# A change to a kernel

A Trainium2 kernel in raw Bass. Each change is traced through the code before it is run; then its result is given, and at the end why.

## The inputs

From the reference program:

~~~python
D_MODEL = 2048
BATCH = 1
SEQ = 256
DEPTH = 1
MEM_LEN = 256
MEM_HEADS = 4
MEM_HEAD_DIM = D_MODEL // MEM_HEADS
BLOCK_Q = 128
SB_HEADS = 8
SB_HEAD_DIM = D_MODEL // 16
SB_WIDTH = SB_HEADS * SB_HEAD_DIM
DIFF_HEADS = 8
DIFF_V_DIM = D_MODEL // 16
DIFF_QK_DIM = DIFF_V_DIM // 2
DIFF_Q_WIDTH = DIFF_HEADS * 2 * DIFF_QK_DIM
DIFF_WIDTH = DIFF_HEADS * DIFF_V_DIM
MIX_WIDTH = SB_WIDTH + DIFF_WIDTH
IN_SPLITS = (SB_WIDTH, SB_WIDTH, SB_WIDTH, DIFF_Q_WIDTH, DIFF_Q_WIDTH, DIFF_WIDTH)
IN_WIDTH = sum(IN_SPLITS)
ROPE_DIM = DIFF_QK_DIM // 4
ROPE_THETA = 500000.0
PEER_HEADS = 8
N_KEYS = 128
N_EXPERTS = N_KEYS * N_KEYS
PEER_TOPK = 16
PEER_QUERY_DIM = 256
PEER_HALF = PEER_QUERY_DIM // 2
PEER_TOKEN_BLOCK = 128
LN_EPS = 1e-5
RMS_EPS = 1e-6
DEEPNORM_ALPHA = (2 * DEPTH) ** 0.25
DEEPNORM_BETA = (8 * DEPTH) ** -0.25
kernel_name = "hybrid_stickbreak_diffattn_peer_deepnorm"
_drawn_inputs = setup_inputs
def setup_inputs(seed: int = 0) -> dict:
    key = jax.random.key(seed)
    ks = jax.random.split(key, 24)
    f32 = jnp.float32
    beta = DEEPNORM_BETA
    nrm = lambda k, shape: jax.random.normal(k, shape, dtype=f32)
    col_scale = jnp.concatenate([jnp.ones((2 * SB_WIDTH,), f32), beta * jnp.ones((SB_WIDTH,), f32),
                                 jnp.ones((2 * DIFF_Q_WIDTH,), f32), beta * jnp.ones((DIFF_WIDTH,), f32)])
    mkv_scale = jnp.concatenate([jnp.ones((D_MODEL,), f32), beta * jnp.ones((D_MODEL,), f32)])
    return {
        "x": nrm(ks[0], (BATCH, SEQ, D_MODEL)),
        "mem": nrm(ks[1], (BATCH, MEM_LEN, D_MODEL)),
        "w_in": nrm(ks[2], (DEPTH, D_MODEL, IN_WIDTH)) * (D_MODEL ** -0.5) * col_scale,
        "sb_norm_gain": 1.0 + 0.02 * nrm(ks[3], (DEPTH, SB_HEADS, SB_HEAD_DIM)),
        "df_lambda": 0.1 * nrm(ks[4], (DEPTH, 4, DIFF_QK_DIM)),
        "df_subln_gain": 1.0 + 0.02 * nrm(ks[5], (DEPTH, DIFF_V_DIM)),
        "w_o": nrm(ks[6], (DEPTH, MIX_WIDTH, D_MODEL)) * (MIX_WIDTH ** -0.5) * beta,
        "ln1_gain": 1.0 + 0.02 * nrm(ks[7], (DEPTH, D_MODEL)),
        "ln1_bias": 0.02 * nrm(ks[8], (DEPTH, D_MODEL)),
        "w_mq": nrm(ks[9], (DEPTH, D_MODEL, D_MODEL)) * (D_MODEL ** -0.5),
        "w_mkv": nrm(ks[10], (DEPTH, D_MODEL, 2 * D_MODEL)) * (D_MODEL ** -0.5) * mkv_scale,
        "w_mo": nrm(ks[11], (DEPTH, D_MODEL, D_MODEL)) * (D_MODEL ** -0.5) * beta,
        "ln2_gain": 1.0 + 0.02 * nrm(ks[12], (DEPTH, D_MODEL)),
        "ln2_bias": 0.02 * nrm(ks[13], (DEPTH, D_MODEL)),
        "w_pq": nrm(ks[14], (DEPTH, D_MODEL, PEER_HEADS * PEER_QUERY_DIM)) * (D_MODEL ** -0.5),
        "peer_sub_keys": nrm(ks[15], (DEPTH, 2, N_KEYS, PEER_HALF)) * (PEER_HALF ** -0.5),
        "peer_u": nrm(ks[16], (DEPTH, N_EXPERTS, D_MODEL)) * (D_MODEL ** -0.5),
        "peer_v": nrm(ks[17], (DEPTH, N_EXPERTS, D_MODEL)) * beta,
        "ln3_gain": 1.0 + 0.02 * nrm(ks[18], (DEPTH, D_MODEL)),
        "ln3_bias": 0.02 * nrm(ks[19], (DEPTH, D_MODEL)),
    }
def setup_inputs(seed=0):
    import zlib
    import numpy as np
    out = dict(_drawn_inputs(seed))
    spreads = {}
    factors = {'df_lambda': 3.234,
     'ln3_gain': 23.036,
     'ln3_bias': 23.541,
     'df_subln_gain': 2.676,
     'sb_norm_gain': 2.927}
    for name, (base, spread) in spreads.items():
        noise = np.random.default_rng([zlib.crc32(name.encode()), seed]).standard_normal(out[name].shape)
        drawn = base * np.exp(spread * noise) if base else spread * noise
        out[name] = __import__('jax').numpy.asarray(drawn.astype(out[name].dtype))
    for name, factor in factors.items():
        out[name] = (out[name] * factor).astype(out[name].dtype)
    return out
~~~

## The kernel

This version passes the check below. Parts that the changes do not touch are left out, as marked.

~~~python
import math
from collections import namedtuple
from contextlib import ExitStack
import concourse.bass as bass
from concourse import mybir
F32 = mybir.dt.float32
F32R = mybir.dt.float32r
U32 = mybir.dt.uint32
ALU = mybir.AluOpType
ACT = mybir.ActivationFunctionType
AX_X = mybir.AxisListType.X
P = 128
BANK = 512
# ... lines 14 to 21 left out
        self.eng, self.sem, self.base, self.n = eng, sem, 0, 0
# ... lines 23 to 33 left out
def layer_program(nc, x, mem, w_in, sb_gain, df_lambda, df_gain, w_o, ln1_g, ln1_b, w_mq, w_mkv,
                  w_mo, ln2_g, ln2_b, w_pq, sub_keys, peer_u, peer_v, ln3_g, ln3_b, rope, out):
    D = x.shape[2]
    NT = x.shape[1] // P
    T = NT * P
    KB = D // P
    SK = 2
    NS = KB // SK
    NP = D // BANK
# ... lines 43 to 50 left out
    MB = KB // MH
    SB_SCALE, DF_SCALE, M_SCALE = DH ** -0.5, QD ** -0.5, (D // MH) ** -0.5
    assert (P, T, KB, NP) == (DH, 2 * P, 16, 4) and NKEY == P and PH == SBH == 8
# ... lines 54 to 61 left out
    with ExitStack() as ctx:
        def sb(name, cols, dt=F32):
            return ctx.enter_context(nc.sbuf_tensor(name, [P, cols], dt))
        def sem(name):
            return ctx.enter_context(nc.semaphore(name))
        RC = NT * D
        RAW, SPLIT = 8, 4
        SC = SK * BANK
        base = -(-nc.sbuf_base // 32) * 32
        TEMPS = 5632
        MASKS = 3 * P + T
        arena = sb("arena", 7 * RC + (RAW + 2 * SPLIT) * SC + TEMPS + MASKS + SBW)
        def at(name, col, cols, dt=F32):
            return nc.alloc_sbuf_tensor_at(name, [P, cols], dt, offset=base + 4 * col)
        RING = (RAW + 2 * SPLIT) * SC
# ... lines 77 to 83 stand in the diff
        ta = at("temps", TA, TEMPS)
        ta_parts = at("temp_parts", TA, TEMPS, F32R)
        sbg = at("sb_gains", TA + TEMPS, SBW)
        masks = at("masks", TA + TEMPS + SBW, MASKS)
        before, neg_after, neg_ones = [masks[:, n * P:(n + 1) * P] for n in range(3)]
        causal = masks[:, 3 * P:3 * P + T]
        split_ring = at("split_ring", RAW * SC, 2 * SPLIT * SC, F32R)
        def blocks(r):
            return r[:, :].rearrange("p (k t) -> p k t", k=KB)
        def rows(r):
            return r[:, :].rearrange("p (t n) -> p t n", t=NT)
        def parts(hi, lo):
            return [[r[:, k * T:(k + 1) * T] for k in range(KB)] for r in (hi, lo)]
        def mixed_rest(k):
            kind, b, hh = k // SBH, k % SBH // 2, k % 2
            c = kind * D + hh * SBW + b * T
            return p3[:, c:c + T]
        xT = memT = parts(p0, p4)
# ... lines 102 to 109 stand in the diff
        z1 = x1 = rows(r2)
        df_qk = rows(r3)
        gain_bias = [[r[:, n * D:(n + 1) * D] for n in range(2)] for r in (ta, r4)]
        x_in, mkT, x2 = rows(r5), blocks(r5), rows(r5)
        mem_in, mem_turned = r6[:, :], r5[:, :]
        mv, key_scores = rows(r6), rows(r6)
        def slots(r, n, first=0):
            return [r[:, (first + s) * SC:(first + s + 1) * SC] for s in range(n)]
        raw, w_hi, w_lo = slots(ring, RAW), slots(split_ring, SPLIT), slots(split_ring, SPLIT, SPLIT)
        UW = KB // 2 * P
# ... lines 120 to 132 left out
        u_raw = [at(f"u_raw{s}", HOME[5] + s * UW, UW) for s in range(US)]
        u_t = [at(f"u_turned{s}", HOME[5] + (US + s) * UW, UW) for s in range(US)]
        u_lo = [at(f"u_lo{s}", HOME[5] + (US + s) * UW, UW, F32R) for s in range(US)]
        u_hi = [at(f"u_hi{s}", HOME[5] + (2 * US + s) * UW, UW, F32R) for s in range(US)]
# ... lines 137 to 141 left out
        r0_end, r1_end, r5_end = HOME[0] + RC, HOME[1] + RC, HOME[5] + RC
        v_raw = [at("v_raw0", HOME[0] + 2 * HALF, HALF), at("v_raw1", HOME[5] + HALF, HALF),
                 at("v_raw2", HOME[5], HALF), at("v_raw3", HOME[1] + 2 * HALF, HALF)]
        v_hi = [at("v_hi0", HOME[5] + 2 * HALF, HALF, F32R), at("v_hi1", HOME[3] + 2 * HALF, HALF, F32R)]
        v_lo = [at("v_lo0", TA + TEMPS + SBW // 2, HALF, F32R), at("v_lo1", HOME[3] + 3 * HALF, HALF, F32R)]
# ... lines 147 to 151 left out
        out_t = [[at("first_out_t0", r0_end - HALF, HALF), at("first_out_t1", r1_end - HALF, HALF)],
                 [at(f"second_out_t{n}", 5 * RC + n * HALF, HALF) for n in range(2)]]
        out_turned = at("out_turned", 2 * RC, 2 * HALF)
        dumped = at("dumped", 5 * RC + 2 * HALF, HALF)
        x2_back, y_out = rows(at("x2_back", 0, RC)), rows(at("y_out", RC, RC))
        ends = at("last_gain_bias", 2 * RC, 2 * D)
# ... lines 158 to 160 left out
        held_hi, held_lo = [[at(f"held_{n}{j}", 3 * RC + (2 * j + m) * HALF, HALF, F32R) for j in range(HELD_V)]
# ... lines 162 to 208 left out
        tk_first, tk_last = search_temps(r4, 0), search_temps(r0, 0)
# ... lines 210 to 222 left out
        ps = ctx.enter_context(nc.psum_tensor("ps", [P, 8, BANK], F32))
        def bank(b, n=1):
            return ps[:, b:b + n, :].rearrange("p b c -> p (b c)")
        x_landed = [sem(f"x_landed{q}") for q in range(NP)]
        mem_landed, small_landed = sem("mem_landed"), sem("small_landed")
        w_landed = [sem(f"w_landed{s}") for s in range(RAW)]
        hi_ready, lo_ready, w_used = sem("hi_ready"), sem("lo_ready"), sem("w_used")
        first_half_done = sem("first_half_done")
        pool_step, dve_step, act_step = sem("pool_step"), sem("dve_step"), sem("act_step")
# ... lines 232 to 238 stand in the diff
        e_ready, sp_ready = sem("e_ready"), sem("sp_ready")
        s_ready, stick_ready = sem("s_ready"), sem("stick_ready")
        smax_ready, p_ready, wexp_in, wexp_out = sem("smax_ready"), sem("p_ready"), sem("wexp_in"), sem("wexp_out")
        w_ready, pw_ready = sem("w_ready"), sem("pw_ready")
        o_ready, pT_ready, pT_copied = sem("o_ready"), sem("pT_ready"), sem("pT_copied")
        ss_ready, ms_ready, rms_ready, o_normed = sem("ss_ready"), sem("ms_ready"), sem("rms_ready"), sem("o_normed")
        do_ready, oT_ready, oT_hi, oT_copied = sem("do_ready"), sem("oT_ready"), sem("oT_hi"), sem("oT_copied")
# ... lines 246 to 273 left out
        PS = 2 * NS
        IN_PAIRS = w_in.shape[2] // (2 * BANK)
        MKV0 = IN_PAIRS
        MEM_PANELS = w_mkv.shape[2] // BANK - 1
        WO_AT = 2 * MKV0 + MEM_PANELS
        MV_AT = WO_AT + NP
        MQ0 = (MV_AT + 1) // 2
        MO0 = MQ0 + NP // 2
        PQ0 = MO0 + NP // 2
        BODIES = SBH // 2
        CREDIT = 2
# ... lines 285 to 290 left out
        def _(sp):
            def load_x(qs):
                for q in qs:
                    cols = slice(q * BANK, (q + 1) * BANK)
                    sp.dma_start(x_in[:, :, cols], x_rows[:, :, cols]).then_inc(x_landed[q], 16)
            def load_pair(w, i, pair, first=False):
                for j in range(PS):
                    if not (first and j < RAW):
                        sp.wait_ge(lo_ready, pair * PS + (j + 1 - RAW))
                    cols = w[0][:, bass.ds(i * 2 * BANK + (j // NS) * BANK, BANK)]
                    src = cols.rearrange("(s k p) n -> s p k n", s=NS, p=P)[j % NS]
                    dst = raw[j % RAW].rearrange("p (k n) -> p k n", k=SK)
# ... lines 303 to 305 left out
            def load_panel(w, q, at):
                for j in range(NS):
                    sp.wait_ge(lo_ready, at * NS + (j + 1 - RAW))
                    src = w[0][:, q * BANK:(q + 1) * BANK].rearrange("(s k p) n -> s p k n", s=NS, p=P)[j]
                    sp.dma_start(raw[j].rearrange("p (k n) -> p k n", k=SK), src).then_inc(w_landed[j], 16)
            def load_panel_by_quarters(w, cols, at):
                rows_of = w[0].rearrange("(q k s) n -> q s k n", q=4, k=KB)
                for j in range(NS):
                    sp.wait_ge(lo_ready, at * NS + (j + 1 - RAW))
                    for q in range(4):
                        dst = raw[j][32 * q:32 * q + 32, :].rearrange("p (k n) -> p k n", k=SK)
                        sp.dma_start(dst, rows_of[q][:, SK * j:SK * j + SK, cols]).then_inc(w_landed[j], 16)
# ... lines 318 to 324 left out
            with sp.Fori(0, MEM_PANELS) as i:
                load_panel_by_quarters(w_mkv, bass.ds(i * BANK, BANK), i + 2 * MKV0)
            for q in range(NP):
                load_panel(w_o, q, WO_AT + q)
            load_panel_by_quarters(w_mkv, slice(MEM_PANELS * BANK, (MEM_PANELS + 1) * BANK), MV_AT)
            for w, first_pair in ((w_mq, MQ0), (w_mo, MO0)):
                with sp.Fori(0, w.shape[2] // (2 * BANK)) as i:
                    load_pair(w, i, i + first_pair)
            def load_query_weights(pair, js):
                rows_of = w_pq[0].rearrange("(m q k s) n -> m q s k n", m=2, q=4, k=KB // 2)
                for j in js:
                    sp.wait_ge(lo_ready, (PQ0 + pair) * PS + (j + 1 - RAW))
                    m, k = j % NS // 4, SK * (j % 4)
                    cols = slice((2 * pair + j // NS) * BANK, (2 * pair + j // NS + 1) * BANK)
                    for q in range(4):
                        dst = raw[j % RAW][32 * q:32 * q + 32, :].rearrange("p (k n) -> p k n", k=SK)
                        sp.dma_start(dst, rows_of[m][q][:, k:k + SK, cols]).then_inc(w_landed[j % RAW], 16)
# ... lines 342 to 406 left out
            for n, (t, first, end) in enumerate(stores):
                cols = slice(first * BANK, end * BANK)
# ... lines 409 to 412 left out
        def _(pe):
# ... lines 414 to 421 left out
            def part_products(kind, w, parts_of, nth, b0, opens=False, closes=False):
                for k in range(SK):
                    kk = nth * SK + k
                    first, last = kk == 0 and opens, kk == KB - 1 and closes
                    for nb in range(NT if kind == "rows" else 4):
                        for n, a in enumerate(parts_of):
                            if kind == "rows":
                                m = nc.tensor.matmul(ps[:, b0 + nb, :], a[kk][:, nb * P:(nb + 1) * P],
                                                     w[:, k * BANK:(k + 1) * BANK], start=first and n == 0, stop=last)
                            else:
                                m = nc.tensor.matmul(ps[:, b0 + nb // 2, (nb % 2) * T:(nb % 2 + 1) * T],
                                                     w[:, k * BANK + nb * P:k * BANK + (nb + 1) * P], a[kk],
                                                     start=first and nb % 2 == 0 and n == 0, stop=last and nb % 2 == 1,
                                                     skip_group_check=True)
                return m
            def slices(kind, js, pair, acts, par, spare):
                b0 = 2 * par
                for j in js:
                    if j % NS == 0:
                        pe.wait_ge(proj_taken, pair * 2 + j // NS + CREDIT - spare)
                    pe.wait_ge(hi_ready, pair * PS + j + 1)
                    part_products(kind, w_hi[j % SPLIT], acts, j % NS, b0, opens=True)
                    pe.wait_ge(lo_ready, pair * PS + j + 1)
                    m = part_products(kind, w_lo[j % SPLIT], acts[:1], j % NS, b0, closes=True)
                    m.then_inc(w_used, 1)
            def joined_slices(js, pair, b0):
                for j in js:
                    if j % NS == 0:
                        pe.wait_ge(proj_taken, pair * 2 + j // NS + CREDIT - 1)
                    pe.wait_ge(hi_ready, pair * PS + j + 1)
                    for k in range(SK):
                        kk = j % NS * SK + k
                        for nb in range(4):
                            nc.tensor.matmul(ps[:, b0 + nb, :].rearrange("p (m t) -> p m t", m=2),
                                             w_hi[j % SPLIT][:, k * BANK + nb * P:k * BANK + (nb + 1) * P],
                                             x_lo_hi[:, :, kk * T:(kk + 1) * T], start=kk == 0, stop=False,
                                             skip_group_check=True)
                    pe.wait_ge(lo_ready, pair * PS + j + 1)
                    for k in range(SK):
                        kk = j % NS * SK + k
                        for nb in range(4):
                            m = nc.tensor.matmul(ps[:, b0 + nb, T:2 * T],
# ... lines 464 to 469 stand in the diff
                b0 = 2 * par
                pair, end = at // 2, at % 2 * NS + NS
                ends = range(end - apart, end)
                slices("rows", range(end - NS, end - apart), pair, acts, par, 1)
                for t in range(NT):
                    for j in ends:
                        if t == 0:
                            pe.wait_ge(lo_ready, pair * PS + j + 1)
                        hi, lo = w_hi[j % SPLIT], w_lo[j % SPLIT]
                        for k in range(SK):
                            kk = j % NS * SK + k
                            a_hi, a_lo = acts[0][kk], acts[1][kk]
                            for n, (a, w) in enumerate(((a_hi, hi), (a_hi, lo), (a_lo, hi))):
                                m = nc.tensor.matmul(ps[:, b0 + t, :], a[:, t * P:(t + 1) * P],
                                                     w[:, k * BANK:(k + 1) * BANK], start=False,
                                                     stop=kk == KB - 1 and n == 2)
                        if t == NT - 1:
                            m.then_inc(w_used, 1)
                    if t == 0:
                        m.then_inc(first_half_done, 1)
            def panel(kind, s, pair, acts, flip=0):
                slices(kind, range(s * NS, (s + 1) * NS), pair, acts, s ^ flip, 1)
            def section(kind, first_pair, pairs, acts, flip=0):
                with pe.Fori(first_pair, first_pair + pairs) as pair:
                    for s in range(2):
                        panel(kind, s, pair, acts, flip)
            def rest_of_pair(pair, acts):
                slices("cols", range(4, NS), pair, acts, 0, 1)
                panel("cols", 1, pair, acts)
# ... lines 499 to 515 left out
            joined_slices(range(NS, PS), 0, 4)
# ... lines 517 to 519 left out
            panel("rows", 0, IN_PAIRS - 1, xT, flip=1)
            panel("rows", 1, IN_PAIRS - 1, xT, flip=1)
            def memory_slices(first, end):
                for m in range(first, end):
                    slices("cols" if m // NS < NP else "rows", [m % PS], MKV0 + m // PS, memT, 0, 0)
            def attention_body(b, chunks):
                pe.wait_ge(k_staged, b + 1)
                pe.wait_ge(oT_copied, b * 2 - 1 + CREDIT)
                pe.wait_ge(proj_taken, 2 * MKV0 - 1 + CREDIT)
# ... lines 529 to 535 left out
                pe.wait_ge(pT_copied, b * 2 + CREDIT)
# ... lines 537 to 546 left out
                pe.wait_ge(o_normed, b * 2 + CREDIT)
                pe.wait_ge(oT_copied, b * 2 + CREDIT)
# ... lines 549 to 559 left out
                for hh in range(2):
                    pe.wait_ge(sp_ready, b * 2 + hh + 1)
                    nc.tensor.matmul(ps[:, 2 + hh, 0:ZC], neg_after[:, :], sp_z[hh], start=True, stop=False,
                                     skip_group_check=True)
                    nc.tensor.matmul(ps[:, 2 + hh, P:T], neg_ones[:, :], sp_z[hh][:, T:ZC], start=False, stop=True,
                                     skip_group_check=True).then_inc(stick_ready, 1)
# ... lines 566 to 582 left out
                for hh in range(2):
                    pe.wait_ge(pT_copied, b * 2 + hh + 1 + CREDIT)
# ... lines 585 to 592 left out
                pe.wait_ge(o_normed, b * 2 + 1 + CREDIT)
# ... lines 594 to 597 left out
                pe.wait_ge(o_normed, b * 2 + 2 + CREDIT)
# ... lines 599 to 604 left out
            pe.wait_ge(oT_copied, 2 * BODIES + CREDIT)
# ... lines 606 to 613 left out
            def turn_norm(src, nth, done, pair, acts, lead, turned_before=0):
# ... lines 615 to 619 left out
                for g in range(8):
                    if g == 0:
                        pe.wait_ge(proj_taken, pair * 2 - 1 + CREDIT)
                    pe.wait_ge(turned_hi, nth + g + 1)
                    pe.wait_ge(hi_ready, pair * PS + g + 1)
                    part_products("cols", w_hi[g % SPLIT], acts[:1], g, 0, opens=True)
                    if lead == 1 and g < 7:
                        turn_group(g + 1)
                    pe.wait_ge(lo_ready, pair * PS + g + 1)
                    part_products("cols", w_lo[g % SPLIT], acts[:1], g, 0)
                    pe.wait_ge(turned_taken, nth + g + 1)
                    m = part_products("cols", w_hi[g % SPLIT], acts[1:], g, 0, closes=True)
                    m.then_inc(w_used, 1)
# ... lines 633 to 639 stand in the diff
                for t in range(NT):
                    for kb in range(MB):
                        m = nc.tensor.matmul(ps[:, 4 + h, t * T:(t + 1) * T], cqT[:, h * MB + kb, t * P:(t + 1) * P],
                                             mkT[:, h * MB + kb, :], start=kb == 0, stop=kb == MB - 1)
                m.then_inc(cs_ready, 1)
            def turn_shares(h):
                pe.wait_ge(cn_ready, h + 1)
                if h == 0:
                    pe.wait_ge(proj_taken, 2 * MO0 - 1 + CREDIT)
# ... lines 649 to 670 left out
            for g in range(KB // 2):
# ... lines 672 to 674 left out
            for pair in range(MO0, MO0 + NP // 2):
                for s in range(2):
# ... lines 677 to 680 left out
                    elif pair < MO0 + NP // 2 - 1 or s == 0:
                        panel("rows", s, pair, coT, flip=1)
# ... lines 683 to 688 left out
            keep_clock(6, p1, 11, BANK)
            pe.wait_ge(keysT_copied, 1)
            turn_norm(x2, 24, 8, PQ0, x2T, lead=1)
            def key_products(pair, s):
                pe.wait_ge(proj_taken, pair * 2 + s + 1 + CREDIT)
                pe.wait_ge(ks_copied, pair * 2 + s - 2 * PQ0 + CREDIT - 1)
# ... lines 695 to 707 left out
            def split_unit(i, h, slot, b):
                def half_sums(u, halves, done):
                    for k in range(KB // 2):
                        kk = h * (KB // 2) + k
                        for n in halves:
                            m = nc.tensor.matmul(ps[:, b, 0:ET], u[:, k * P:(k + 1) * P], x2T[n][kk][:, 0:ET],
                                                 start=not done and kk == 0 and n == 0, stop=done and kk == KB - 1)
# ... lines 715 to 740 left out
            def hi_tile(slot, e, b, tile, start=False):
                return nc.tensor.matmul(ps[:, tile, 0:PAIR], v_hi[slot][:, tile * P:(tile + 1) * P],
                                        e_pair[e][:, b * PAIR:(b + 1) * PAIR], start=start, stop=False,
                                        skip_group_check=True)
            def lo_tile(slot, e, b, tile):
                return nc.tensor.matmul(ps[:, tile, 0:ET], v_lo[slot][:, tile * P:(tile + 1) * P],
                                        e_pair[e][:, b * PAIR:b * PAIR + ET], start=False, stop=False,
                                        skip_group_check=True)
# ... lines 749 to 811 left out
            def held_products(t, q, j, start):
                e_at = slice(t * P, (t + 1) * P)
                hi, lo = [r[j][:, q * BANK:(q + 1) * BANK] for r in (held_hi, held_lo)]
                for n, (e, v) in enumerate(((held_e_hi, hi), (held_e_hi, lo), (held_e_lo, hi))):
                    nc.tensor.matmul(ps[:, 2 * t + q, :], e[:, j, e_at], v, start=start and n == 0, stop=False,
                                     skip_group_check=True)
            def add_turned(t, q):
                for k in range(4):
                    tile = out_t[1][q][:, k * OUT_T + t * P:k * OUT_T + (t + 1) * P]
                    m = nc.tensor.matmul(ps[:, 2 * t + q, k * P:(k + 1) * P], tile, ident[:, :], start=False, stop=False,
                                         skip_group_check=True)
# ... lines 823 to 838 left out
        def _(act):
            steps = Steps(act, act_step)
            act.sem_inc(proj_taken, CREDIT)
            act.sem_inc(ks_copied, CREDIT)
            act.sem_inc(oT_copied, CREDIT)
            act.sem_inc(gelu_ready, HELD)
            act.sem_inc(pT_copied, CREDIT)
            def copy_turned(dst, nth, groups):
                for g in groups:
                    act.wait_ge(turned, nth + g + 1)
                    nc.scalar.activation(dst[:, g * 2 * T:(g + 1) * 2 * T], ps[:, 4 + (nth + g) % 4, :],
                                         ACT.Copy).then_inc(turned_hi, 1)
            def copy_memory(g):
                act.wait_ge(turned, 16)
                act.wait_ge(w_used, (2 * IN_PAIRS - 1) * NS + g + 1)
                nc.scalar.activation(p0[:, g * 2 * T:(g + 1) * 2 * T], mem_turned[:, g * 2 * T:(g + 1) * 2 * T],
                                     ACT.Copy).then_inc(turned_hi, 1)
# ... lines 856 to 862 left out
            def split_hi(pair, js, start=False):
                for j in js:
# ... lines 865 to 868 left out
                    if not start:
                        act.wait_ge(w_used, pair * PS + (j + 1 - SPLIT))
                    nc.scalar.activation(w_hi[j % SPLIT], raw[j % RAW], ACT.Copy).then_inc(hi_ready, 1)
            def take(kind, dst, col, pair, s, b0):
                act.wait_ge(w_used, pair * PS + (s + 1) * NS)
                if kind == "rows":
                    nc.scalar.activation(dst[:, :, bass.ds(col, BANK)], ps[:, b0:b0 + 2, :],
                                         ACT.Copy).then_inc(proj_taken, 1)
                else:
                    nc.scalar.activation(dst[:, bass.ds(col, 2 * BANK)], bank(b0, 2), ACT.Copy).then_inc(proj_taken, 1)
            def split_pair(pair, take_panel=lambda s: None, first=4):
                for s in range(2):
                    split_hi(pair, range(first if s == 0 else 12, 11 + 8 * s))
                    take_panel(s)
                    split_hi(pair, [11 + 8 * s])
            def section(kind, dst, first_pair, pairs, width=BANK):
                with act.Fori(0, pairs) as i:
                    split_pair(i + first_pair,
                               lambda s: take(kind, dst, (i * 2 + s) * width, i + first_pair, s, 2 - 2 * s))
# ... lines 888 to 901 left out
            for pair in range(2):
# ... lines 903 to 905 left out
                for s in range(2):
                    split_hi(pair, range(4 + 8 * s if pair + s else 8, 11 + 8 * s))
                    act.wait_ge(w_used, pair * PS + (s + 1) * NS)
                    nc.scalar.activation(qk_tiles(2 * pair + s), ps[:, 4 * s:4 * s + 4, 0:T], ACT.Copy).then_inc(qk_copied, 1)
# ... lines 910 to 914 left out
            take("rows", df_v, 0, last, 0, 2)
# ... lines 916 to 921 left out
            take("rows", df_v, BANK, last, 1, 0)
            copy_memory(7)
            split_hi(last, [19])
            def memory_ahead(first, end):
                for m in range(first, end):
                    if (m + 1) % NS == 0:
                        q = m // NS
                        kind, dst, col = ("cols", r5, q * 2 * BANK) if q < NP else ("rows", mv, (q - NP) * BANK)
                        take(kind, dst, col, MKV0 + q // 2, q % 2, 0)
                    split_hi(MKV0 + m // PS, [m % PS + 4])
            def attention_body(b, chunks):
                for hh in range(2):
                    act.wait_ge(dfT_ready, b * 2 + hh + 1)
                    nc.scalar.activation(dfT[hh], ps[:, 4 + hh, :], ACT.Copy).then_inc(dfT_copied, 1)
                middle = (chunks[0] + chunks[1]) // 2
                for hh in range(2):
                    act.wait_ge(z_ready, b * 2 + hh + 1)
                    for dst, src, func, scale in ((e_z[hh], ps[:, 2 + hh, 0:ZC], ACT.Copy, SB_SCALE),
# ... lines 940 to 963 left out
                for hh in range(2):
                    act.wait_ge(pT_ready, b * 2 + hh + 1)
                    nc.scalar.activation(pT[hh], ps[:, 4 + hh, 0:ZC], ACT.Copy).then_inc(pT_copied, 1)
# ... lines 967 to 973 left out
                nc.scalar.activation(p1[:, bass.ds(b * 2 * T, 2 * T)], ps[:, 2, :], ACT.Copy).then_inc(oT_hi, 1)
                memory_ahead(chunks[3], chunks[4])
                act.wait_ge(oT_ready, b * 2 + 2)
                nc.scalar.activation(p1[:, bass.ds(b * 2 * T + SBH * T, 2 * T)], ps[:, 7, :],
                                     ACT.Copy).then_inc(oT_hi, 1)
# ... lines 979 to 982 left out
            for at in range(WO_AT, MV_AT):
                split_hi(at // 2, range(at % 2 * NS + 4, at % 2 * NS + NS + 4))
            split_hi(MV_AT // 2, range(MV_AT % 2 * NS + 4, MV_AT % 2 * NS + 10))
            copy_turned(p1, 16, [0])
            split_hi(MQ0, [2])
            copy_turned(p1, 16, [1])
            act.wait_ge(proj_taken, MV_AT + CREDIT)
# ... lines 990 to 998 stand in the diff
                    n = 2 * h + t
                    m = nc.scalar.activation(c_p[:, h, t, :], ps[:, 4 + h, t * T:(t + 1) * T], ACT.Exp,
                                             bias=nmx[:, n:n + 1], scale=M_SCALE, accum_out=dsum[:, n:n + 1])
                m.then_inc(cp_ready, 1)
            def copy_shares(h):
                act.wait_ge(cT_ready, h + 1)
                nc.scalar.activation(c_pT[:, h, :, :], ps[:, h, :].rearrange("p (m q) -> p m q", m=NT),
                                     ACT.Copy).then_inc(cT_copied, 1)
# ... lines 1007 to 1012 left out
            for g in range(KB // 2):
                act.wait_ge(co_ready, g + 1)
                nc.scalar.activation(p1[:, g * 2 * T:(g + 1) * 2 * T], ps[:, 4 + g % 4, :], ACT.Copy)\
                    .then_inc(co_hi, 1)
            for pair in range(MO0, MO0 + NP // 2):
                split_pair(pair)
            act.wait_ge(keysT_ready, 1)
            nc.scalar.activation(keysT[:, :], ps[:, 7, 0:2 * NKEY], ACT.Copy).then_inc(keysT_copied, 1)
            copy_turned_norm(24, PQ0)
            def copy_scores(n, tk, panels=NP):
                act.wait_ge(ks_copied, panels + CREDIT)
                nc.scalar.activation(tk.sc, r6[:, bass.ds(n * 2 * NKEY, 2 * NKEY)], ACT.Copy).then_inc(sc_ready, 1)
            def gate_exps(n, tk):
                act.wait_ge(top_ready, n + 1)
                nc.scalar.activation(tk.ntop, tk.top[:, 0:1], ACT.Copy, scale=-1.0).then_inc(ntop_ready, 1)
                act.wait_ge(ntop_ready, n + 1)
                nc.scalar.activation(tk.top, tk.top, ACT.Exp, bias=tk.ntop, accum_out=tk.gsum).then_inc(gexp_ready, 1)
            def gate_shares(n, tk):
                act.wait_ge(gexp_ready, n + 1)
                act.wait_ge(gsum_ready, n + 1)
                nc.scalar.activation(gate_all[:, bass.ds(n * TOPK, TOPK)], tk.top, ACT.Copy, scale=tk.gsum).then_inc(gate_ready, 1)
            def unit_hi(u, slot):
                act.wait_ge(u_turned, u + 1)
                nc.scalar.activation(u_hi[slot][:, :], u_t[slot][:, :], ACT.Copy).then_inc(u_hi_ready, 1)
            for i in range(NP // 2):
                def take_scores(s):
                    act.wait_ge(ks_ready, i * 2 + s + 1)
                    nc.scalar.activation(key_scores[:, :, bass.ds((i * 2 + s) * BANK, BANK)],
                                         ps[:, 4 + 2 * s:6 + 2 * s, :], ACT.Copy).then_inc(ks_copied, 1)
                def take_queries(s):
                    act.wait_ge(w_used, (PQ0 + i) * PS + (s + 1) * NS)
                    if s == 0:
                        act.wait_ge(ks_copied, i * 2 + CREDIT)
                    nc.scalar.activation(pq_st[s].rearrange("p b t -> p (b t)"), bank(2 * s, 2),
                                         ACT.Copy).then_inc(proj_taken, 1)
                if i == 0:
                    split_hi(PQ0, range(8, 11))
                    take_queries(0)
# ... lines 1051 to 1057 left out
                    take_queries(1)
# ... lines 1059 to 1062 left out
                else:
# ... lines 1064 to 1066 left out
                    take_queries(0)
# ... lines 1068 to 1076 left out
                    take_queries(1)
# ... lines 1078 to 1100 left out
            def expert_parts(col, pair, scaled=None):
                if scaled is not None:
                    act.wait_ge(e_scaled, scaled)
                nc.scalar.activation(e_hi[pair % 2], by_block(E[:, bass.ds(col, PAIR)]), ACT.Copy).then_inc(e_hi_ready, 1)
            def v_part(n, landed, slot, used=None):
# ... lines 1106 to 1108 left out
                nc.scalar.activation(v_hi[n % 2][:, :], v_raw[slot][:, :], ACT.Copy).then_inc(v_hi_ready, 1)
# ... lines 1110 to 1117 left out
            def copy_tiles(h, tiles):
                for tile in tiles:
# ... lines 1120 to 1124 left out
                    nc.scalar.activation(dst, ps[:, tile, ET:PAIR], ACT.Copy).then_inc(tile_copied, 1)
# ... lines 1126 to 1151 left out
            def held_expert_parts(p):
                first = (PASS_PAIRS - HELD_V // 2 + p) * PAIR
                nc.scalar.activation(held_e_hi[:, 2 * p:2 * p + 2, 0:ET],
                                     E[:, first:first + PAIR].rearrange("p (b t) -> p b t", b=2),
                                     ACT.Copy).then_inc(e_hi_ready, 1)
            def held_v_part(j):
                act.wait_ge(v_landed[j], HALVES // 4 * 16)
                nc.scalar.activation(held_hi[j][:, :], v_raw[j][:, :], ACT.Copy).then_inc(v_hi_ready, 1)
# ... lines 1160 to 1171 left out
            nc.scalar.activation(dumped[:, :], y_out[:, 0, 0:HALF], ACT.Copy, accum_out=row_sums[:, 0:1]).then_inc(sum_done, 1)
# ... lines 1173 to 1181 left out
        def _(pool):
            steps = Steps(pool, pool_step)
            pool.sem_inc(o_normed, CREDIT)
# ... lines 1185 to 1207 left out
            for n in range(P * T // ZW):
                pool.wait_ge(w_used, 5 * n + 4)
# ... lines 1210 to 1228 left out
            pool.wait_ge(proj_taken, 2 * MKV0 - 2 + CREDIT)
# ... lines 1230 to 1234 left out
            pool.wait_ge(w_used, WO_AT * NS)
# ... lines 1236 to 1265 left out
            for n in range(NT * PH):
# ... lines 1267 to 1271 left out
                for j in range(n * TOPK, (n + 1) * TOPK):
                    pool.indirect_dma_start(gates_by_one, bass.IndirectOffsetOnAxis(ap=idx_all[:, j:j + 1], axis=0),
                                            gate_all[:, j:j + 1], None, compute_op=ALU.add).then_inc(g_added, 16)
# ... lines 1275 to 1331 left out
            pool.dma_start(x2_back[P - PICKED:P, 1, :], line_sum[0:PICKED, :], accum_op=ALU.add).then_inc(line_folded, 16)
# ... lines 1333 to 1336 left out
        def _(dve):
# ... lines 1338 to 1347 left out
            def split_lo(pair, js):
                for j in js:
                    dve.wait_ge(hi_ready, pair * PS + j + 1)
                    nc.vector.tensor_tensor(w_lo[j % SPLIT], raw[j % RAW], w_hi[j % SPLIT].bitcast(F32),
                                            ALU.subtract).then_inc(lo_ready, 1)
# ... lines 1353 to 1361 left out
            def add_qk(n):
                dve.wait_ge(qk_copied, n + 1)
                nc.vector.tensor_tensor(qk_tiles(n), qk_tiles(n), ps[:, 4 * (n % 2):4 * (n % 2) + 4, T:2 * T],
                                        ALU.add).then_inc(proj_taken, 1)
# ... lines 1366 to 1398 left out
            dve.wait_ge(proj_taken, 10 + CREDIT)
# ... lines 1400 to 1424 left out
            def rms_norm(b, nth, src_bank, sums, root, gain_of, dst):
                dve.wait_ge(ss_ready, nth)
                nc.vector.tensor_scalar(sums, sums, 1.0 / DH, RMS_EPS, ALU.mult, ALU.add).then_inc(ms_ready, 1)
# ... lines 1428 to 1436 left out
            def attention_body(b, chunks):
# ... lines 1438 to 1459 left out
                for hh in range(2):
                    dve.wait_ge(stick_ready, b * 2 + hh + 1)
                    nc.vector.tensor_tensor(e_z[hh], e_z[hh], ps[:, 2 + hh, 0:ZC], ALU.add).then_inc(wexp_in, 1)
# ... lines 1463 to 1469 left out
                for hh in range(2):
                    p2 = (s_t0[:, 2 * hh + 1, :], s_t1[hh][:, 1, :])
                    p1 = (s_t0[:, 2 * hh, :], s_t1[hh][:, 0, :])
# ... lines 1473 to 1497 left out
            def residual(z, x_old, at):
                for q in range(NP if at == WO_AT else NP - 1):
# ... lines 1500 to 1503 left out
                    if q == NP - 1:
# ... lines 1505 to 1509 left out
                        dve.wait_ge(w_used, pair * PS + (s + 1) * NS)
                        nc.vector.scalar_tensor_tensor(out=z[:, 1, cols], in0=x_old[:, 1, cols], scalar=ALPHA,
                                                       in1=ps[:, b0 + 1, :], op0=ALU.mult, op1=ALU.add).then_inc(proj_taken, 1)
                        split_lo(MV_AT // 2, [MV_AT % 2 * NS + 2])
                        dve.wait_ge(proj_taken, at + q + 1 + CREDIT)
                        steps.did(nc.vector.bn_stats(stats[:, 1, q, :], z[:, 1, cols]))
                        split_lo(MV_AT // 2, [MV_AT % 2 * NS + 3])
                        continue
                    dve.wait_ge(w_used, pair * PS + (s + 1) * NS)
                    for t in range(NT):
                        m = nc.vector.scalar_tensor_tensor(out=z[:, t, cols], in0=x_old[:, t, cols], scalar=ALPHA,
                                                           in1=ps[:, b0 + t, :], op0=ALU.mult, op1=ALU.add)
                        if t == NT - 1:
                            m.then_inc(proj_taken, 1)
                        else:
                            steps.did(m)
                    if q < NP - 1:
                        split_lo(pair, [11 + 8 * s])
                    steps.wait()
                    for t in range(NT):
                        if t == NT - 1:
                            dve.wait_ge(proj_taken, at + q + 1 + CREDIT)
# ... lines 1532 to 1546 left out
            def scaled_group(dst, nth, t, g):
                now, bias = [a[:, g * T:(g + 1) * T] for a in (dst[:, t], gain_bias[nth][1])]
                m = nc.vector.scalar_tensor_tensor(out=now, in0=now, scalar=rstd[:, t:t + 1], in1=bias,
                                                   op0=ALU.mult, op1=ALU.add)
# ... lines 1551 to 1560 left out
            def first_norm():
# ... lines 1562 to 1565 left out
                nc.vector.tensor_scalar(veps, mvar[:, :, 1], LN_EPS, None, ALU.add).then_inc(var_ready, 1)
                dve.wait_ge(gb_landed, 32)
                normalize(z1, x1, 0, 0)
                for j in range(4, 8):
                    split_lo(MV_AT // 2, [MV_AT % 2 * NS + j])
                    normalize(z1, x1, 0, j - 3)
                for g in range(8):
                    turned_lo((p1, p3), 16, [g])
                    split_lo(MQ0, [g])
                    if g < 3:
                        normalize(z1, x1, 0, g + 5)
            def second_norm():
                at = 2 * MO0 + NP - 1
                cols = slice((NP - 1) * BANK, NP * BANK)
                split_lo(at // 2, range(12, 17))
                for t in range(NT):
                    if t == 0:
                        dve.wait_ge(first_half_done, 2)
                    else:
                        dve.wait_ge(w_used, (at + 1) * NS)
                    m = nc.vector.scalar_tensor_tensor(out=x1[:, t, cols], in0=x1[:, t, cols], scalar=ALPHA,
                                                       in1=ps[:, t, :], op0=ALU.mult, op1=ALU.add)
                    if t == 0:
                        chain(m)
                    else:
                        m.then_inc(proj_taken, 1)
                        dve.wait_ge(proj_taken, at + 1 + CREDIT)
                    chain(nc.vector.bn_stats(stats[:, t, NP - 1, :], x1[:, t, cols]))
                    chain(nc.vector.bn_aggr(mvar[:, t, :], stats[:, t].rearrange("p q c -> p (q c)")))
                    nc.vector.tensor_scalar(veps[:, t:t + 1], mvar[:, t, 1:2], LN_EPS, None, ALU.add).then_inc(var_ready, 1)
# ... lines 1596 to 1602 left out
                        scaled_group(x2, 1, t, g)
                for g in range(8):
                    turned_lo((p1, p3), 24, [g])
                    if g < 7:
                        split_lo(PQ0, [g + 1])
                    if g < 6:
                        normalize(x1, x2, 1, g + 2)
# ... lines 1610 to 1616 stand in the diff
                chain(nc.vector.tensor_reduce(mx[:, 2 * h:2 * h + 2], ps[:, 4 + h, :].rearrange("p (t m) -> p t m", t=NT),
                                              AX_X, ALU.max))
                nc.vector.tensor_scalar(nmx[:, 2 * h:2 * h + 2], mx[:, 2 * h:2 * h + 2], -M_SCALE, None,
                                        ALU.mult).then_inc(cmax_ready, 1)
            def cross_shares(h):
                dve.wait_ge(cp_ready, h + 1)
                chain(nc.vector.reciprocal(rsum[:, 2 * h:2 * h + 2], dsum[:, 2 * h:2 * h + 2]))
# ... lines 1624 to 1632 left out
            for g in range(KB // 2):
                hi, lo = [r[:, g * 2 * T:(g + 1) * 2 * T] for r in (p1, p3)]
# ... lines 1635 to 1638 left out
            def turn_unit(u, slot, nth, held=True):
# ... lines 1640 to 1642 left out
                nc.vector.transpose(u_t[slot][:, :].rearrange("p (k c r) -> p c k r", k=KB // 2, c=4),
                                    u_raw[slot][:, :].rearrange("p (c k s) -> p c k s", c=4, k=KB // 2)).then_inc(u_turned, 1)
# ... lines 1645 to 1648 left out
            def search(n, tk, gap):
# ... lines 1650 to 1666 left out
                steps.did(nc.vector.tensor_tensor(grid(tk.cand), tk.val[:, 0:16].unsqueeze(2).to_broadcast([P, TOPK, TOPK]),
                                                  tk.val[:, 16:32].unsqueeze(1).to_broadcast([P, TOPK, TOPK]), ALU.add))
# ... lines 1669 to 1695 left out
                steps.did(nc.vector.tensor_reduce(tk.picked, grid(tk.hot_v), AX_X, ALU.add))
                gap(13)
                steps.did(nc.vector.scalar_tensor_tensor(out=tk.idxf, in0=tk.picked[:, 0:16], scalar=float(NKEY),
                                                         in1=tk.picked[:, 16:32], op0=ALU.mult, op1=ALU.add))
# ... lines 1700 to 1702 left out
                nc.vector.tensor_scalar(idx_all[:, bass.ds(n * TOPK, TOPK)], tk.idxf, float(T), token[:, bass.ds(n, 1)],
                                        ALU.mult, ALU.add).then_inc(idx_ready, 1)
            GROUPS = 13
            split_lo(PQ0, range(8, 13))
            rests_at = (2, 4, 7, 9, 12)
            for n in range(EARLY):
                def rest_between(k):
                    steps.wait()
                    if k in rests_at:
                        split_lo(PQ0, [13 + 6 * n + rests_at.index(k)])
                dve.wait_ge(sc_ready, n + 1)
                search(n, tk_first, rest_between)
                split_lo(PQ0, [18 + 6 * n])
            split_lo(PQ0, range(13 + 6 * EARLY, 2 * PS))
# ... lines 1717 to 1767 left out
            def take_tiles(h, tiles):
                for tile in tiles:
                    dve.wait_ge(tile_copied, h * 8 + tile + 1)
                    dst = out_t[h][tile // 4][:, tile % 4 * OUT_T:tile % 4 * OUT_T + ET]
                    nc.vector.tensor_tensor(dst, dst, ps[:, tile, 0:ET], ALU.add).then_inc(tile_taken, 1)
# ... lines 1773 to 1804 left out
            def line_work(n):
# ... lines 1806 to 1808 left out
                if n == DOTS_AT:
                    dve.wait_ge(line_used, LINES // 2)
                    nc.vector.tensor_reduce(line_dot, line_half.rearrange("p (c q) -> p c q", q=2), AX_X,
                                            ALU.add).then_inc(line_used, 1)
# ... lines 1813 to 1885 left out
            def scaled(t, src, ends):
                for c in ends:
                    nc.vector.scalar_tensor_tensor(out=y_out[:, t, c], in0=src[:, c], scalar=rstd[:, t:t + 1],
                                                   in1=bias3_b[:, c], op0=ALU.mult, op1=ALU.add).then_inc(y_ready, 1)
# ... lines 1890 to 1901 left out
            nc.vector.tensor_scalar(veps[:, 0:1], square_sum, 1.0 / D, LN_EPS, ALU.mult, ALU.add).then_inc(var_ready, 1)
# ... lines 1903 to 1908 left out
            nc.vector.tensor_scalar(veps[:, 1:2], mvar[:, 1, 1:2], LN_EPS, None, ALU.add).then_inc(var_ready, 1)
# ... lines 1910 to 1938 left out
~~~

## The check

Each version is built for the chip and then run in the instruction-level simulator with its race detector on. The run must end, and the outputs must be finite and agree with the reference within bounds. A version can fail by a data race, a semaphore race, a deadlock, NaN or inf, wrong values, a read of memory that it has not written, or a refusal by the build. The simulator fills memory that was never written with NaN and refuses most reads of bytes that still belong to an earlier tile.

## Change 1, to the kernel above

~~~diff
--- before.py
+++ after.py
@@ -77,7 +77,8 @@
         HOME = {n: RING + s * RC for s, n in enumerate((2, 4, 6, 0, 1, 3, 5))}
         TA = RING + 7 * RC
         r0, r1, r2, r3, r4, r5, r6 = [at(f"region{n}", HOME[n], RC) for n in range(7)]
-        p1, p3 = [at(f"parts{n}", HOME[n], RC, F32R) for n in (1, 3)]
+        p1_p3 = at("parts1_and_3", HOME[1], 2 * RC, F32R)
+        p1, p3 = p1_p3[:, 0:RC], p1_p3[:, RC:2 * RC]
         p4_to_0 = at("parts4_to_0", HOME[4], HOME[0] + RC - HOME[4], F32R)[:, :]
         p4, p0 = p4_to_0[:, 0:RC], p4_to_0[:, 2 * RC:3 * RC]
         ring = at("weight_ring", 0, RING)
@@ -102,8 +103,10 @@
         x_lo_hi = p4_to_0.rearrange("p (m n) -> p m n", m=3)[:, 0:3:2, :]
         mixedT = [parts(p1, p3)[0], [mixed_rest(k) for k in range(KB)]]
         x1T = coT = x2T = parts(p1, p3)
+        x1_hi_lo = p1_p3[:, :].rearrange("p (m n) -> p m n", m=2)
         mixed_lo = p3[:, :].rearrange("p (m h n) -> p m h n", m=2, h=2)
         cqT = blocks(r0)
+        second_queries = cqT[:, 4:8, :]
         def qk_tiles(n):
             return r1[:, n * 4 * T:(n + 1) * 4 * T].rearrange("p (b t) -> p b t", b=4)
         sb_v, df_v = rows(r2)[:, :, 0:SBW], rows(r2)[:, :, SBW:D]
@@ -232,7 +235,7 @@
         consts_ready = sem("consts_ready")
         turned, turned_hi, turned_taken = sem("turned"), sem("turned_hi"), sem("turned_taken")
         proj_taken = sem("proj_taken")
-        qk_copied = sem("qk_copied")
+        qk_copied, query_copied = sem("qk_copied"), sem("query_copied")
         roped = sem("roped")
         k_staged, df_staged = sem("k_staged"), sem("df_staged")
         z_ready, dfT_ready, dfT_copied = sem("z_ready"), sem("dfT_ready"), sem("dfT_copied")
@@ -464,6 +467,26 @@
                                                  w_lo[j % SPLIT][:, k * BANK + nb * P:k * BANK + (nb + 1) * P],
                                                  xT[0][kk], start=False, stop=kk == KB - 1, skip_group_check=True)
                     m.then_inc(w_used, 1)
+            def joined_queries(js, pair):
+                for j in js:
+                    if j % NS == 0:
+                        pe.wait_ge(proj_taken, pair * 2 + j // NS + CREDIT - 1)
+                    pe.wait_ge(hi_ready, pair * PS + j + 1)
+                    for k in range(SK):
+                        kk = j % NS * SK + k
+                        for nb in range(4):
+                            nc.tensor.matmul(ps[:, 4 + nb, :].rearrange("p (m t) -> p m t", m=2),
+                                             w_hi[j % SPLIT][:, k * BANK + nb * P:k * BANK + (nb + 1) * P],
+                                             x1_hi_lo[:, :, kk * T:(kk + 1) * T], start=kk == 0, stop=False,
+                                             skip_group_check=True)
+                    pe.wait_ge(lo_ready, pair * PS + j + 1)
+                    for k in range(SK):
+                        kk = j % NS * SK + k
+                        for nb in range(4):
+                            m = nc.tensor.matmul(ps[:, 4 + nb, 0:T],
+                                                 w_lo[j % SPLIT][:, k * BANK + nb * P:k * BANK + (nb + 1) * P],
+                                                 x1T[0][kk], start=False, stop=kk == KB - 1, skip_group_check=True)
+                    m.then_inc(w_used, 1)
             def one_panel(kind, at, acts, par):
                 slices(kind, range(at % 2 * NS, at % 2 * NS + NS), at // 2, acts, par, 1)
             def last_panel(at, acts, par, apart):
@@ -633,7 +656,7 @@
                     if lead == 2 and g + 2 < 8:
                         turn_group(g + 2)
             turn_norm(x1, 16, 0, MQ0, x1T, lead=2, turned_before=2)
-            panel("cols", 1, MQ0, x1T)
+            joined_queries(range(NS, PS), MQ0)
             section("cols", MQ0 + 1, NP // 2 - 1, x1T)
             def cross_scores(h):
                 pe.wait_ge(proj_taken, 2 * MO0 - int(h < MH - 1) + CREDIT)
@@ -990,9 +1013,16 @@
             take("rows", mv, (NP - 1) * BANK, MV_AT // 2, MV_AT % 2, 2)
             split_hi(MQ0, [3])
             copy_turned_norm(16, MQ0, 2)
+            def take_queries(i, s):
+                if (i, s) == (0, 1):
+                    act.wait_ge(w_used, (MQ0 + 1) * PS)
+                    nc.scalar.activation(second_queries, ps[:, 4:8, 0:T], ACT.Copy).then_inc(query_copied, 1)
+                    return
+                if i == 1:
+                    act.wait_ge(proj_taken, 2 * MQ0 + 2 + CREDIT)
+                take("cols", r0, (i * 2 + s) * 2 * BANK, i + MQ0, s, 2 * s)
             for i in range(NP // 2):
-                split_pair(i + MQ0, lambda s: take("cols", r0, (i * 2 + s) * 2 * BANK, i + MQ0, s, 2 * s),
-                           first=4 if i else 8)
+                split_pair(i + MQ0, lambda s: take_queries(i, s), first=4 if i else 8)
             def share_exps(h):
                 act.wait_ge(cmax_ready, h + 1)
                 for t in range(NT):
@@ -1610,7 +1640,10 @@
             dve.wait_ge(z_landed, 16)
             residual(z1, z1, WO_AT)
             first_norm()
-            split_lo(MQ0, range(8, 20))
+            split_lo(MQ0, range(8, 19))
+            dve.wait_ge(query_copied, 1)
+            nc.vector.tensor_tensor(second_queries, second_queries, ps[:, 4:8, T:2 * T], ALU.add).then_inc(proj_taken, 1)
+            split_lo(MQ0, [19])
             split_lo(MQ0 + 1, range(4, 20))
             def cross_max(h):
                 dve.wait_ge(cs_ready, h + 1)
~~~

### Trace

1. Hunks in order.
- a. `p1`, `p3` become slices of one F32R tensor `p1_p3` at HOME[1], 2·RC columns.
- b. New views `x1_hi_lo` (p1_p3 as [p, 2, RC]) and `second_queries = cqT[:, 4:8, :]` in r0.
- c. New semaphore `query_copied`.
- d. PE function `joined_queries`: banks 4–7; waits `proj_taken`, `hi_ready`, `lo_ready`; increments `w_used`.
- e. PE: panel 1 of pair MQ0 uses `joined_queries` instead of `panel` (which wrote banks 2–3).
- f. ACT: `take_queries`; the (0,1) take reads `ps[:, 4:8, 0:T]` and increments `query_copied`; extra `proj_taken` wait for i = 1.
- g. DVE: add of `ps[:, 4:8, T:2T]` into `second_queries`, incrementing `proj_taken`, between `split_lo` 18 and 19.

2. Constants. KB = 16, NS = 8, PS = 16, T = 256, RC = 4096, IN_PAIRS = 6144/1024 = 6, MEM_PANELS = 7, WO_AT = 19, MV_AT = 23, MQ0 = 12, MO0 = 14, CREDIT = 2. Global panels: 23 is the last mv panel, 24–27 the queries. With one increment per panel, `proj_taken` is n + 3 once panels 0..n are taken.

3. Layout. HOME order (2, 4, 6, 0, 1, 3, 5) puts region 1 at slot 4 and region 3 at slot 5, so HOME[3] = HOME[1] + RC and `p1_p3[:, RC:2*RC]` covers the old p3 bytes. Later slicing and writes of p1 and p3 are of the form already applied to `p4, p0`, which are slices of `p4_to_0`; `rearrange` is already applied to `p4_to_0` itself. All writers of p1 and p3 now write under the one name that `x1_hi_lo` reads. No new space is taken.

4. Values. The first matmul writes a whole bank, [2, 256] = 512 fp32, with moving operand hi|lo of block kk: columns 0:T get w_hi·x_hi, T:2T get w_hi·x_lo. `start=kk == 0` falls once per bank, on j = 8, k = 0, and that matmul writes all 512 columns, so all bits are set again at once. The w_lo matmuls add w_lo·x_hi into 0:T. The sum of both halves equals the three products of `slices`. Bank 4 + nb holds weight columns nb·128 onward, which is block 4 + nb of cqT; the old take wrote r0 columns 1024:2048, that is blocks 4–7 at T = 256. `second_queries` is the same bytes in the same order. `w_used` gets 8 increments, 201..208, as before.

5. Are banks 4–7 free when j = 8 starts? They last held the turned groups, `ps[:, 4 + (nth + g) % 4, :]`. PE waited `turned_hi` and `turned_taken` up to 16 + 7 + 1 = 24 inside `turn_norm`, which precedes `joined_queries` in PE's program. That covers ACT's copies and, by its name, DVE's `turned_lo`, whose body is left out. The same waits give p1 and p3 fully written. The entry wait is 24 + 1 + 2 − 1 = 26, panel 23 taken, unchanged from `panel`.

6. ACT (0,1): `w_used >= 13·16 = 208` is the last matmul of j = 15; the Trainium skill, "TensorE: Matmul & The Clock Gate", states that matmuls complete in program order. DVE's add waits `query_copied >= 1`, so ACT's read of banks 4–7 and its write of r0 end before DVE's read. The add has one PSUM input and one SBUF input, all fp32, which is legal. No overlap there.

7. Deadlock around the add? ACT s = 1: `split_hi(12, 12..18)`, take, `split_hi(12, [19])`. j = 18 needs `w_used >= 192 + 15 = 207`, slice 14 done, needing `lo_ready >= 207`; DVE's `split_lo(MQ0, 8..18)` brings `lo_ready` to 211. Slice 15 needs 208, met, so the take runs, then the add. `split_lo(MQ0, [19])` follows with `hi_ready >= 212`. ACT's raw slices need SP loads gated by `lo_ready >= j + 1 − 8`, well behind. No cycle.

8. `proj_taken` ordering. Increments: panel 24 by ACT (→27), panel 25 by DVE (→28), panels 26, 27 by ACT (→29, 30). DVE's increment follows `query_copied`, from an ACT instruction behind the panel-24 take in ACT's FIFO queue. ACT for i = 1 waits `2·12 + 2 + 2 = 28` before take 26, so its increment follows DVE's. Each value has one producer.

9. PE waits in `section("cols", 13, 1, ...)`. Panel 26 (banks 0–1) waits 26 + 0 + 1 = 27: panel 24 taken, which frees banks 0–1. Panel 27 (banks 2–3) waits 28: now DVE's add. Banks 2–3 were last used by panel 23, taken at 26. Does anything write banks 4–7 before the add is done? `cross_scores(h)` writes `ps[:, 4 + h, ...]` after waiting 28 − 1 + 2 = 29 for h < 3 and 30 for h = 3. Both exceed 28, and PE has already passed the wait for 28 in panel 27. The read of cqT blocks 4–7 by h = 1 is ordered behind the add by the same waits.

10. Panel 26 runs on PE while ACT and DVE read banks 4–7; it writes banks 0–1, different banks. Its first four slices need `hi_ready >= 209..212` (j = 16..19 of pair 12) and `lo_ready >= 212` for j = 3, which comes after the add; this delays PE without blocking, as the add needs nothing from panel 26.

11. Same-engine neighbours. ACT's take 24 writes r0 columns 0:1024, take (0,1) 1024:2048, take 26 2048:3072: disjoint. DVE's neighbours `split_lo` touch only `w_lo`, `raw`, `w_hi`. Earlier users of r0's bytes (p0 as memT, read by panel 23 on PE) finish before `w_used` 208, the same gate the old take had. The old `take` waited `pair·PS + 2·NS = 208`, so no wait was lost. The PE function's name and ACT's later redefinition of `take_queries` do not clash: the first is used wholly in the loop before the second `def`.

12. Weighing. Addresses match, values match, each `proj_taken` value keeps a single producer, no cycle appears. The riskiest new access is DVE's read of `ps[:, 4:8, T:2T]` against the later writes of `cross_scores` and ACT's increment for panel 26; `act.wait_ge(proj_taken, 2 * MQ0 + 2 + CREDIT)` and PE's wait for 28 in panel 27 close it. The residual risk is the left-out `turned_lo` body and uses of p1, p3 in left-out lines. The version is expected to pass.

Verdict before the run: it passes the check (chance of passing: 88 in 100).

### Result

The version passed the check.

## Why change 1 passed

A near version read memory that it had not written, or went out of bounds:

~~~text
RuntimeError: Attempt to read data for sbuf tensor parts1_and_3_58 (id: 16) accessed memory that's potentially conflicting with
  - parts1_56 (line 75, 
~~~

From that version to this one:

~~~diff
--- before.py
+++ after.py
@@ -78,6 +78,6 @@
         TA = RING + 7 * RC
         r0, r1, r2, r3, r4, r5, r6 = [at(f"region{n}", HOME[n], RC) for n in range(7)]
-        p1, p3 = [at(f"parts{n}", HOME[n], RC, F32R) for n in (1, 3)]
         p1_p3 = at("parts1_and_3", HOME[1], 2 * RC, F32R)
+        p1, p3 = p1_p3[:, 0:RC], p1_p3[:, RC:2 * RC]
         p4_to_0 = at("parts4_to_0", HOME[4], HOME[0] + RC - HOME[4], F32R)[:, :]
         p4, p0 = p4_to_0[:, 0:RC], p4_to_0[:, 2 * RC:3 * RC]
~~~

The change adds one read that spans regions 1 and 3 at once: the moving operand `x1_hi_lo[:, :, kk * T:(kk + 1) * T]` in `joined_queries`, a view of `p1_p3`. Its bytes are written through `p1` and `p3`, by ACT's `copy_turned(p1, 16, ...)` for groups 0 and 1, presumably by ACT's `copy_turned_norm(16, MQ0, 2)` for the rest, and by DVE's `turned_lo((p1, p3), 16, [g])`; the bodies of the last two are left out.

The line that keeps it right is `p1, p3 = p1_p3[:, 0:RC], p1_p3[:, RC:2 * RC]`. Writers and reader then use one tensor. The addresses agree: HOME's order puts region 1 at slot 4 and region 3 at slot 5, RC = 4096 columns apart.

The near version kept `at(f"parts{n}", ...)` as separate tensors beside `p1_p3`. The addresses were the same, but the writes went in under `parts1` and `parts3`, and no printed line wrote `parts1_and_3`. The message shows this: a read of `parts1_and_3_58` conflicting with `parts1_56`. It names tensors, not an instruction; the reader is likely the first matmul of `joined_queries`.

The deciding rule comes from the message and the check's description: most reads of bytes still belonging to another tile are refused, this one among them. The check runs each version in the simulator only, so neither result speaks for a chip.

The trace in hindsight. The forecast was right. Step 3 decided it: all writers of `p1` and `p3` write "under the one name that `x1_hi_lo` reads", which is the line the near version lacked. Steps 8 and 9 closed the `proj_taken` ordering; 26, 27, 28, 29, 30, 208 and 211 recount correctly. Step 11 has one slip: it speaks of a PE function's name, but both functions named `take_queries` are ACT's and PE's new function is `joined_queries`; its conclusion that nothing clashes stands.

Step 5 rested on the left-out body of `turned_lo`, step 7 on the left-out landing wait in `split_hi`, and step 11 on left-out users of r0. The pass settles these for the simulator's run only. Step 12 ranked the PSUM read as riskiest, while the near run points at the shared tensor name.

To carry over. When a change adds a wider `at(...)` tensor over bytes that existing fixed-address tensors already cover, in order to read them in one access pattern, check that the writers are redefined as slices of that tensor. Matching addresses alone do not satisfy the simulator's ownership check.
